# A change to a kernel

A Trainium2 kernel in raw Bass. Each change is traced through the code before it is run; then its result is given, and at the end why.

## The inputs

From the reference program:

~~~python
D_MODEL = 1024
BATCH = 1
SEQ = 512
DEPTH = 2
D_MIX = D_MODEL
SSD_HEADS = 8
SSD_HEAD_DIM = 64
SSD_WIDTH = SSD_HEADS * SSD_HEAD_DIM
SSD_GROUPS = 2
SSD_STATE = 128
SSD_CONV = 4
SSD_CHUNK = 128
SSD_CONV_DIM = SSD_WIDTH + 2 * SSD_GROUPS * SSD_STATE
MLA_HEADS = 4
MLA_Q_LORA = 256
MLA_KV_LORA = 128
MLA_NOPE = 64
MLA_ROPE = 32
MLA_V = 64
MLA_QK = MLA_NOPE + MLA_ROPE
MLA_WIDTH = MLA_HEADS * MLA_V
ROPE_BASE = 10000.0
MOBA_HEADS = 4
MOBA_HEAD_DIM = 64
MOBA_WIDTH = MOBA_HEADS * MOBA_HEAD_DIM
MOBA_BLOCK = 256
MOBA_TOPK = 3
Q_BLOCK = 128
REL_BUCKETS = 32
REL_MAX_DIST = 128
N_EXPERTS = 16
N_EXPERT_GROUPS = 4
EXPERTS_PER_GROUP = N_EXPERTS // N_EXPERT_GROUPS
TOPK_GROUPS = 1
TOPK_EXPERTS = 2
D_EXPERT = 512
EPS = 1e-6
IN_SIZES = (SSD_WIDTH, SSD_CONV_DIM, SSD_HEADS, MLA_Q_LORA, MLA_KV_LORA, MLA_ROPE, MOBA_WIDTH, MOBA_WIDTH, MOBA_WIDTH)
N_IN = sum(IN_SIZES)
kernel_name = "hybrid_ssd_mla_moba_moe_block"
~~~

The reference program's inputs, by name, type and shape:

~~~text
x: float32 [1, 512, 1024]
c: float32 [1, 1024]
ada_w: float32 [2, 1024, 6144]
ada_b: float32 [2, 6144]
norm_mix_g: float32 [2, 1024]
norm_ffn_g: float32 [2, 1024]
w_in: float32 [2, 1024, 2728]
ssd_conv_w: float32 [2, 4, 1024]
ssd_conv_b: float32 [2, 1024]
ssd_dt_bias: float32 [2, 8]
ssd_a_log: float32 [2, 8]
ssd_d: float32 [2, 8]
ssd_norm_g: float32 [2, 512]
mla_q_norm_g: float32 [2, 256]
mla_w_uq: float32 [2, 256, 384]
mla_kv_norm_g: float32 [2, 128]
mla_w_ukv: float32 [2, 128, 512]
mla_q_gain: float32 [2, 96]
mla_k_gain: float32 [2, 96]
mla_out_g: float32 [2, 256]
moba_q_gain: float32 [2, 64]
moba_k_gain: float32 [2, 64]
moba_out_g: float32 [2, 256]
rel_bias: float32 [32, 4]
w_out: float32 [2, 1024, 1024]
router_w: float32 [1024, 16]
router_bias: float32 [16]
moe_w_gate: float32 [2, 16, 1024, 512]
moe_w_up: float32 [2, 16, 1024, 512]
moe_w_down: float32 [2, 16, 512, 1024]
~~~

## The kernel

This version passes the check below. Parts that the changes do not touch are left out, as marked.

~~~python
from contextlib import ExitStack
import numpy as np
import concourse.bass as bass
from concourse import mybir
F32 = mybir.dt.float32
F32R = mybir.dt.float32r
I32 = mybir.dt.int32
ACT = mybir.ActivationFunctionType
ALU = mybir.AluOpType
AX = mybir.AxisListType
P = 128
S, D, DEPTH = 512, 1024, 2
T = S // P
# ... lines 14 to 73 left out
class Counted:
    def __init__(self, eng, sem):
        self.eng, self.sem, self.n = eng, sem, 0
    def __call__(self, ins):
        ins.then_inc(self.sem, 1)
        self.n += 1
        self.eng.wait_ge(self.sem, self.n)
def trunk(nc, A, out, cpack, bucket_oh, relv, hf_rows, y_rows, mod_rows):
    ctx = ExitStack()
    address = {}
    def sb(name, shape, dt=F32):
        address[name] = -(-nc.sbuf_base // 32) * 32
        return ctx.enter_context(nc.sbuf_tensor(name, shape, dt))
    sems = []
    def sem(name):
        sems.append(ctx.enter_context(nc.semaphore(name)))
        return sems[-1]
# ... lines 91 to 106 left out
    turn_mark = sb("turn_mark", [1, 1], I32)
# ... lines 108 to 170 left out
    chosen = view(0, 2 * T, D)
# ... lines 172 to 189 left out
    IN_ORDER = (3, 1, 2, 0, 4, 5)
    yL = view(6816, KD, S, of=work_r)
    out_hi = [biasm_r[:, :, :].rearrange("p a b -> p (a b)")] + [view(n, 2048, of=work_r) for n in (17600, 12288, 14336)]
    def hi_chunk(j, k):
        _, a0, _, buf = next(h for h in hi_parts if h[0] == j and h[1] <= k < h[2])
# ... lines 195 to 217 left out
    w12 = sv(824, 8).rearrange("p (a t) -> p a t", a=2)
# ... lines 219 to 261 left out
    zero_wr = sem("further_rows_zeroed")
    slot_ld = [sem(f"slot{n}_loaded") for n in range(6)]
    vch = sem("vector_step")
# ... lines 265 to 268 left out
    wo_ev = sem("w_out_block_out")
# ... lines 270 to 341 left out
    rt_ex = sem("router_exp_done")
    rt_rows = sem("router_rows_in_psum")
    both_dn = sem("choice_done")
    cmp_dn = sem("comparisons_done")
    rk_ps = sem("ranks_in_psum")
    pos_dn = sem("positions_done")
    sel_dn = sem("slot_selectors_done")
    tab_ps = sem("slot_table_in_psum")
    tab_sb = sem("slot_table_out")
    gat = [sem(f"tokens_gathered{n}") for n in range(2)]
    xt_ps = sem("expert_tokens_transposed")
    xt_ev = sem("expert_tokens_columns_out")
    xl_dn = sem("expert_tokens_low_done")
    w_hi = sem("weights_high_done")
    w_lo = sem("weights_low_done")
    d_hi = sem("down_weights_high_done")
    d_lo = sem("down_weights_low_done")
    hl_lo = sem("hidden_columns_low_done")
    gu_ps = sem("gate_up_in_psum")
    sil = sem("gate_silu_done")
    hid_dn = sem("hidden_done")
    ht_ps = sem("hidden_transposed")
    ht_ev = sem("hidden_columns_out")
    y_ps = sem("expert_out_in_psum")
    y_ev = sem("expert_out_scaled")
    yw = [sem(f"expert_out_stored{n}") for n in range(2)]
    turn = sem("further_tile_turn")
    ov_w = sem("further_weights_loaded")
    ov_g = sem("further_tokens_gathered")
    ov_xp = sem("further_tokens_transposed")
    ov_xe = sem("further_tokens_out")
    ov_gu = sem("further_gate_up_in_psum")
    ov_si = sem("further_silu_done")
    ov_hd = sem("further_hidden_done")
    ov_hp = sem("further_hidden_transposed")
    ov_he = sem("further_hidden_out")
    ov_yp = sem("further_out_in_psum")
    ov_ye = sem("further_out_scaled")
# ... lines 380 to 390 stand in the diff
        src = A["ada_w"][0:1, :, 512 * b:512 * b + 512].rearrange("l (k p) n -> p (l k) n", p=P)
        sp.dma_start(start_bufs[b].rearrange("p (k n) -> p k n", k=KD), src).then_inc(first_ada_ld[b], 16)
    def load_first_in(sp, layer):
        b, w = IN_ORDER[0], min(512, NIN - 512 * IN_ORDER[0])
        src = A["w_in"][bass.ds(layer, 1), :, 512 * b:512 * b + w].rearrange("l (k p) n -> p (l k) n", p=P)
        sp.dma_start(slots[1][:, 0:KD * w].rearrange("p (k n) -> p k n", k=KD), src
                     ).then_inc(next_in0, 16)
    def load_mix_gain(sp, layer):
        sp.dma_start(gain[:], A["norm_mix_g"][bass.ds(layer, 1)].broadcast_to([P, D])).then_inc(next_g, 16)
    first_raw, first_lo = slots[1], slots_r[1]
    first_hi = view(8192, 4096, of=work_r)
    def first_in_hi(a):
        a.wait_ge(next_in0, 16)
        for half in range(2):
            cols = slice(2048 * half, 2048 * half + 2048)
            a.activation(first_hi[:, cols], first_raw[:, cols], ACT.Copy).then_inc(in_w_hi, 1)
    def first_in_lo(v, half, highs):
        cols = slice(2048 * half, 2048 * half + 2048)
        v.wait_ge(in_w_hi, highs + half + 1)
        v.tensor_tensor(first_lo[:, cols], first_raw[:, cols], first_hi[:, cols].bitcast(F32), ALU.subtract
                        ).then_inc(in_w_lo, 1)
    def mix_gain(v):
        v.wait_ge(next_g, 16)
        v.scalar_tensor_tensor(mod[:, D:2 * D], mod[:, D:2 * D], 1.0, gain[:], ALU.add, ALU.mult)
    start_acc = [view(16384 + 512 * j, 512) for j in range(2)]
    one_hot = work[0:33, 12288:12932]
    bias_rows = view(13312, MH, 640)
    with nc.Block() as block:
        @block.sync
        def _(sp):
            sp.dma_start(cst[:], cpack).then_inc(par, 16)
            sp.dma_start(one_hot, bucket_oh).then_inc(slot_ld[2], 16)
            sp.dma_start(prow[0:KD, :], A["c"].rearrange("a (k p) -> (a k) p", p=P)).then_inc(modb_ld, 16)
            first_ada(sp, 0)
            first_ada(sp, 1)
            sp.dma_start(sml[0:32, 0:4], A["rel_bias"]).then_inc(gain_ld, 16)
            sp.dma_start(mod[:, 0:2 * D], A["ada_b"][0:1, 0:2 * D].broadcast_to([P, 2 * D])).then_inc(next_b, 16)
            first_ada(sp, 2)
            first_ada(sp, 3)
            load_mix_gain(sp, 0)
            load_first_in(sp, 0)
            sp.dma_start(x[:], A["x"].rearrange("a (t p) d -> p (a t) d", p=P)).then_inc(slot_ld[0], 16)
            sp.dma_start(rw[:], A["router_w"].rearrange("(p k) e -> p k e", p=P)).then_inc(slot_ld[0], 16)
            sp.dma_start(rbias[:], A["router_bias"].rearrange("(a e) -> a e", a=1).broadcast_to([P, NE])
                         ).then_inc(slot_ld[0], 16)
            sp.wait_ge(ach, 6)
            sp.dma_start(relv, bias_rows).then_inc(slot_ld[1], 16)
            sp.wait_ge(slot_ld[1], 16)
            sp.wait_ge(slot_ld[0], 48)
        @block.tensor
        def _(pe):
            def first_ada_block(b, bank):
                pe.wait_ge(first_ada_ld[b], 16)
                w = start_bufs[b].rearrange("p (k n) -> p k n", k=KD)
                for k in range(KD):
                    mm = pe.matmul(ps[bank][:, :], csil[:, k:k + 1].to_broadcast([P, P]), w[:, k, :],
                                   start=k == 0, stop=k == KD - 1)
                mm.then_inc(ada_ps, 1)
            def first_ada_total(j, bank):
                pe.wait_ge(ada_sm, KD * (j + 1))
                pe.matmul(ps[bank][:, :], ones, start_acc[j], start=True, stop=True).then_inc(ada_ps, 1)
            pe.wait_ge(par, 16)
            pe.wait_ge(modb_ld, 16)
            pe.transpose(ps[5][:, 0:KD], prow[0:KD, :], cst[0:KD, C_ID:C_ID + KD]).then_inc(acc_ps, 1)
            pe.wait_ge(ach, 1)
            first_ada_block(0, 6)
            pe.wait_ge(gain_ld, 16)
            pe.wait_ge(vch, 1)
            for h in range(MH):
                w = sml[0:33, h:h + 1].to_broadcast([33, P])
                pe.matmul(ps[h][:, :], w, one_hot[:, 0:512], start=True, stop=True)
                pe.matmul(ps[4][:, P * h:P * h + P], w, one_hot[:, 512:640], start=True, stop=True).then_inc(acc_ps, 1)
            first_ada_total(0, 7)
            first_ada_block(2, 5)
            pe.wait_ge(ach, 3)
            first_ada_total(1, 0)
        @block.vector
        def _(v):
            def first_ada_sum(j, b):
                acc, w = start_acc[j], start_bufs[b].rearrange("p (k n) -> p k n", k=KD)
                v.wait_ge(first_ada_ld[b], 16)
                for k in range(KD):
                    if k:
                        v.wait_ge(ada_sm, KD * j + k)
                        ins = v.scalar_tensor_tensor(acc, w[:, k, :], csil[:, k:k + 1], acc, ALU.mult, ALU.add)
                    else:
                        ins = v.tensor_scalar(acc, w[:, 0, :], csil[:, 0:1], None, ALU.mult)
                    ins.then_inc(ada_sm, 1)
            def first_ada_out(n, b, bank):
                v.wait_ge(ada_ps, n + 1)
                m_ = mod[:, 512 * b:512 * b + 512]
                v.tensor_tensor(m_, ps[bank][:, :], m_, ALU.add).then_inc(g_used, 1)
            v.wait_ge(slot_ld[2], 16)
            v.wait_ge(gain_ld, 16)
            v.tensor_copy(sml[32:33, 0:4], work[32:33, 12928:12932]).then_inc(vch, 1)
            v.wait_ge(par, 16)
            v.tensor_copy(ident16, ident)
            v.tensor_copy(negt16, negt)
            v.wait_ge(ach, 1)
            first_ada_sum(0, 1)
            v.wait_ge(next_b, 16)
            first_ada_out(0, 0, 6)
            first_ada_out(1, 1, 7)
            first_ada_sum(1, 3)
            first_ada_out(2, 2, 5)
            first_ada_out(3, 3, 0)
            v.wait_ge(g_used, 4)
            mix_gain(v)
            first_in_lo(v, 0, 0)
            first_in_lo(v, 1, 0)
        @block.scalar
        def _(a):
            a.wait_ge(acc_ps, 1)
            a.activation(csil[:], ps[5][:, 0:KD], ACT.Silu).then_inc(ach, 1)
            for h in range(MH):
                a.wait_ge(acc_ps, h + 2)
                a.activation(bias_rows[:, h, 0:512], ps[h][:, :], ACT.Copy).then_inc(ach, 1)
            a.activation(bias_rows[:, :, 512:640], ps[4][:, :].rearrange("p (h n) -> p h n", h=MH), ACT.Copy
                         ).then_inc(ach, 1)
            first_in_hi(a)
    nc.all_engine_barrier(sems_to_clear=all_sems)
# ... lines 512 to 570 left out
    with nc.Fori(0, DEPTH) as L:
        def at_layer(ap, names="a n"):
            return ap[bass.ds(L, 1)]
        with nc.Block() as block:
            def load_in(engine, i):
                b, w = IN_ORDER[i], in_width[IN_ORDER[i]]
                src = A["w_in"][bass.ds(L, 1), :, 512 * b:512 * b + w].rearrange("l (k p) n -> p (l k) n", p=P)
                engine.dma_start(slots[RING["in", b]][:, 0:KD * w].rearrange("p (k n) -> p k n", k=KD), src
                                 ).then_inc(slot_ld[RING["in", b]], 16)
            @block.sync
            def _(sp):
                def load_out(b):
                    sp.wait_ge(*read_by_pe("in", IN_ORDER[4 + b]))
                    src = A["w_out"][bass.ds(L, 1), :, 512 * b:512 * b + 512].rearrange("l (k p) n -> p (l k) n", p=P)
                    sp.dma_start(slots[RING["out", b]].rearrange("p (k n) -> p k n", k=KD), src
                                 ).then_inc(slot_ld[RING["out", b]], 16)
                def load_mla():
                    slot, loaded = slots[RING["mla", 0]], slot_ld[RING["mla", 0]]
                    src = A["mla_w_uq"][bass.ds(L, 1)].rearrange("l (k p) n -> p (l k) n", p=P)
                    sp.dma_start(slot[:, 0:768].rearrange("p (k n) -> p k n", k=2), src).then_inc(loaded, 16)
                    src = A["mla_w_ukv"][bass.ds(L, 1)].rearrange("l p n -> p (l n)")
                    sp.dma_start(slot[:, 768:1280], src).then_inc(loaded, 16)
                def load_ada(m, half):
                    layer, b = ada_block(m, L)
                    buf, loaded, _ = ada_piece(m, half)
# ... lines 596 to 598 left out
                def load_ada_bias(j, loaded):
                    layer, b = ada_block(4 * j, L)
# ... lines 601 to 607 left out
                rows = [(A["ssd_conv_w"][bass.ds(L, 1)].rearrange("l k (f p) -> (l k f) p", p=P), 0, 32, P),
                        (A["ssd_conv_b"][bass.ds(L, 1)].rearrange("l (f p) -> (l f) p", p=P), 32, 8, P),
                        (A["mla_q_norm_g"][bass.ds(L, 1)].rearrange("l (f p) -> (l f) p", p=P), 40, 2, P),
                        (A["mla_kv_norm_g"][bass.ds(L, 1)].rearrange("l (f p) -> (l f) p", p=P), 42, 1, P),
                        (A["ssd_norm_g"][bass.ds(L, 1)].rearrange("l (f p) -> (l f) p", p=P), 43, 4, P),
                        (A["mla_out_g"][bass.ds(L, 1)].rearrange("l (f p) -> (l f) p", p=P), 47, 2, P),
                        (A["moba_out_g"][bass.ds(L, 1)].rearrange("l (f p) -> (l f) p", p=P), 49, 2, P),
                        (A["mla_q_gain"][bass.ds(L, 1)], 51, 1, DQ), (A["mla_k_gain"][bass.ds(L, 1)], 52, 1, DQ),
                        (A["moba_q_gain"][bass.ds(L, 1)], 53, 1, HP), (A["moba_k_gain"][bass.ds(L, 1)], 54, 1, HP)]
                for src, r0, nr, w in rows:
                    sp.dma_start(prow[r0:r0 + nr, 0:w], src).then_inc(par, 16)
                for n, name in enumerate(("ssd_dt_bias", "ssd_a_log", "ssd_d")):
                    sp.dma_start(hpar[:, n, :], A[name][bass.ds(L, 1)].broadcast_to([P, NH])).then_inc(par, 16)
# ... lines 621 to 655 left out
                sp.dma_start(mod[:, 2 * D:4 * D], mod_rows[bass.ds(L, 1), 2 * D:4 * D].broadcast_to([P, 2 * D])
                             ).then_inc(modb_ld, 16)
                sp.wait_ge(pv_ps, 8 * T)
                sp.dma_start(mod[:, 4 * D:], mod_rows[bass.ds(L, 1), 4 * D:].broadcast_to([P, 2 * D])).then_inc(modb_ld, 16)
# ... lines 660 to 662 left out
                def load_expert(n, j, number):
                    w, k = ((w_gate, KD), (w_up, KD), (w_down, 4))[j]
                    sp.dma_start(slots[n].rearrange("p (k n) -> p k n", k=k),
                                 w[bass.ds(L * NE + number, 1)].rearrange("o p k n -> p (o k) n")
# ... lines 667 to 670 left out
                sp.dma_start(gain[:], A["norm_ffn_g"][bass.ds(L, 1)].broadcast_to([P, D])).then_inc(gain_ld, 16)
                sp.wait_ge(*read_by_pe("out", 0))
                load_expert(1, 1, 0)
                sp.wait_ge(wo_ev, 8)
# ... lines 675 to 698 left out
                load_first_in(sp, (L + 1) % DEPTH)
                sp.dma_start(mod[:, 0:2 * D], mod_rows[bass.ds(L + 1, 1), 0:2 * D].broadcast_to([P, 2 * D])
                             ).then_inc(next_b, 16)
                sp.wait_ge(y_ps, 2 * (NTL - 1))
                load_mix_gain(sp, (L + 1) % DEPTH)
                sp.wait_ge(next_b, 16)
                nov = sp.value_load(ctl[0:1, 0:1], min_val=0, max_val=NOV)
                with sp.If(nov > 1):
                    with sp.Fori(0, NOV - 1) as i:
                        with sp.If(nov > i + 1):
                            sp.wait_ge(turn, i + 1)
                            eid = sp.value_load(ctl[0:1, bass.ds(i + 2, 1)], min_val=0, max_val=NE - 1)
                            for j, (w, k) in enumerate(((w_gate, KD), (w_up, KD), (w_down, 4))):
                                sp.dma_start(FURTHER[j].rearrange("p (k n) -> p k n", k=k),
                                             w[bass.ds(L * NE + eid, 1)].rearrange("o p k n -> p (o k) n")
                                             ).then_inc(ov_w, 16)
            @block.tensor
            def _(pe):
                def bank_free(n):
                    if n >= 2:
                        kind = groups[n - 2][0]
                        pe.wait_ge({"in": win_ev, "out": wo_ev}[kind], out_before(n - 1, kind))
# ... lines 721 to 752 left out
                def keep_warm(count):
                    for _ in range(count):
# ... lines 755 to 758 left out
                for i, b in enumerate(IN_ORDER):
                    wd = in_width[b]
                    w_parts = [in_part(b, half) for half in range(2)]
                    for t in range(T):
# ... lines 763 to 766 left out
                        for k in range(KD):
# ... lines 768 to 771 left out
                            _, lo, hi = (ap.rearrange("p (k n) -> p k n", k=4)[:, k % 4, :] for ap in w_parts[k // 4])
# ... lines 773 to 881 left out
                def turn_k(h):
                    if h <= 4:
                        pe.wait_ge(q_sb, h + 1)
                    elif h == 5:
# ... lines 886 to 892 left out
                def scores(n):
# ... lines 894 to 900 left out
                    elif n > 4 * T:
                        pe.wait_ge(bm_cp, T)
                    elif n > 0:
# ... lines 904 to 906 left out
                def turn_p(n):
# ... lines 908 to 911 left out
                    elif n > 4 * T:
                        pe.wait_ge(seg_dn, 2 * T)
                    elif n > 0:
# ... lines 915 to 920 left out
                def pv(n):
# ... lines 922 to 925 left out
                    elif t == 0 and h == 5:
                        pe.wait_ge(y_dn, T)
                    elif t == 0 and h > 0:
# ... lines 929 to 1019 left out
                def out_products(b, t, ks, opens=False, closes=False):
                    n = group_no[("out", b, t)]
                    for k in ks:
                        if t == 0 and k % 4 in (0, 2):
                            pe.wait_ge(out_w_lo, 2 * b + k // 4 + 1)
                        _, lo, hi = (ap.rearrange("p (k n) -> p k n", k=4)[:, k % 4, :] for ap in out_part(b, k // 4))
# ... lines 1026 to 1084 left out
                def gate_up(e, odd, first=False):
                    pe.wait_ge(xl_dn, 2 * e + 2)
                    if not first:
# ... lines 1088 to 1102 left out
                def down(e, odd, first=False):
# ... lines 1104 to 1106 left out
                    if not first:
# ... lines 1108 to 1126 left out
                gate_up(0, 0, first=True)
                turn_x(1, 1)
                turn_h(0)
                for e in range(1, NTL):
# ... lines 1131 to 1133 left out
                    down(e - 1, (e - 1) % 2, first=e == 1)
# ... lines 1135 to 1141 left out
                with pe.If(nov > 1):
                    pe.wait_ge(y_ev, 2 * NTL)
                    with pe.Fori(0, NOV - 1) as i:
                        with pe.If(nov > i + 1):
                            for b in range(2):
                                for t in range(T):
                                    by_token(b, t).then_inc(cb_ps, 1)
                            pe.wait_ge(ov_x, i + 1)
                            pe.wait_ge(ov_g, 16 * i + 16)
                            for j in range(2):
                                for k in range(4):
                                    tr = pe.transpose(ps[2 + j][:, P * k:P * k + P],
                                                      xg[:, 1, P * (4 * j + k):P * (4 * j + k) + P], ident)
                            tr.then_inc(ov_xp, 1)
                            pe.wait_ge(ov_xe, i + 1)
                            pe.wait_ge(ov_w, 48 * i + 48)
                            for j in range(2):
                                w = FURTHER[j].rearrange("p (k n) -> p k n", k=KD)
                                for k in range(KD):
                                    mm = pe.matmul(ps[j][:, :], xeT[:, k, :], w[:, k, :], start=k == 0, stop=k == KD - 1)
                            mm.then_inc(ov_gu, 1)
                            pe.wait_ge(ov_hd, i + 1)
                            for k in range(4):
                                tr = pe.transpose(ps[4][:, P * k:P * k + P], hid[:, P * k:P * k + P], ident)
                            tr.then_inc(ov_hp, 1)
                            pe.wait_ge(ov_he, i + 1)
                            w = FURTHER[2].rearrange("p (k n) -> p k n", k=4)
                            for b in range(2):
                                for k in range(4):
                                    mm = pe.matmul(ps[6 + b][:, :], hT[:, k, :], w[:, k, 512 * b:512 * b + 512],
                                                   start=k == 0, stop=k == 3)
                            mm.then_inc(ov_yp, 1)
                            pe.wait_ge(ov_ye, i + 1)
                for b in range(2):
                    pe.wait_ge(y_ev, 2 * (NTL - 1) + b + 1)
                    for t in range(T):
                        by_token(b, t).then_inc(cb_ps, 1)
            @block.scalar
# ... lines 1180 to 1186 stand in the diff
                                 accum_out=ss_x[:, t:t + 1]).then_inc(xss, 1)
                def in_weights_hi(i):
                    if i:
                        a.wait_ge(*in_loaded(IN_ORDER[i]))
                    for half in range(2):
                        raw, _, hi = in_part(IN_ORDER[i], half)
                        if i == 1 and half == 0:
                            a.wait_ge(hrow_dn, 2)
                        if i == 2 and half == 0:
                            a.wait_ge(zero_wr, 16)
                        if i == 1 and half == 1:
                            a.wait_ge(hrow_dn, T)
                        a.activation(hi, raw, ACT.Copy).then_inc(in_w_hi, 1)
                def columns_out(base, t):
                    for j in range(2):
                        n = 2 * (base + t) + j
                        a.wait_ge(h_ps, n + 1)
                        a.activation((actT if base else actT_r)[:, 4 * j:4 * j + 4, P * t:P * t + P],
                                     h_bank(base, t, j)[:, :].rearrange("p (k n) -> p k n", k=4), ACT.Copy
                                     ).then_inc(h_ev, 1)
                def row_block_out(n, i, t):
                    c0 = 512 * IN_ORDER[i] - 1024
                    a.wait_ge(acc_ps, n + 1)
                    a.activation(proj[:, t, c0:c0 + in_width[IN_ORDER[i]]], ps[n % 2][:, 0:in_width[IN_ORDER[i]]],
                                 ACT.Copy).then_inc(win_ev, 1)
                for t in range(T):
                    if t == T - 1:
                        row_block_out(0, 0, 0)
                    x_squares(t, False)
                    columns_out(0, t)
                in_weights_hi(1)
                a.wait_ge(ach, step.n)
                def conv_silu(f):
                    a.wait_ge(conv_dn, f + 1)
                    a.wait_ge(pads, 2)
                    a.activation(xbcT[:, f, 3:3 + S], yt[:, f % 2, :], ACT.Silu).then_inc(silu_dn, 1)
                def ada_row_out(m, bank):
                    a.wait_ge(ada_ps, m + 1)
# ... lines 1225 to 1241 left out
                for i, b in enumerate(IN_ORDER):
                    for t in range(T):
# ... lines 1244 to 1247 left out
                        elif b == 0:
                            a.activation(proj[:, t, 0:512], ps[n % 2][:, :], ACT.Silu).then_inc(win_ev, 1)
                        elif n:
# ... lines 1251 to 1328 left out
                def out_weights_hi(b, half):
                    if half == 0:
                        a.wait_ge(*out_loaded(b))
                    raw, _, hi = out_part(b, half)
# ... lines 1333 to 1410 left out
                def weights_hi(e, odd, parts, first=False):
                    for m in parts:
                        j, k0, k1, buf = hi_parts[m]
                        if m % 2 == 0:
                            a.wait_ge(*expert_loaded(e, odd, j))
                            if not first:
# ... lines 1417 to 1419 left out
                for t in range(T):
# ... lines 1421 to 1423 left out
                    if t == T - 2:
                        weights_hi(0, 0, (0,), first=True)
# ... lines 1426 to 1431 left out
                weights_hi(0, 0, (1, 2, 3), first=True)
# ... lines 1433 to 1437 left out
                def silu(e, first=False):
                    a.wait_ge(gu_ps, 2 * e + 1)
                    if not first:
# ... lines 1441 to 1445 left out
                def down_hi(e, odd):
# ... lines 1447 to 1449 left out
                    elif e:
# ... lines 1451 to 1455 left out
                def expert_turn(e, odd, first=False):
                    silu(e, first)
# ... lines 1458 to 1463 left out
                for e in range(NTL - 1):
                    expert_turn(e, e % 2, first=e == 0)
# ... lines 1466 to 1472 left out
                with a.If(nov > 1):
                    with a.Fori(0, NOV - 1) as i:
                        with a.If(nov > i + 1):
# ... lines 1476 to 1483 left out
            @block.vector
            def _(v):
                step = Counted(v, vch)
# ... lines 1487 to 1499 left out
                        return
                    buf, loaded, count = ada_piece(m, k // 4)
                    if k % 4 == 0:
                        v.wait_ge(loaded, count)
                    w = buf[:, 512 * (k % 4):512 * (k % 4) + 512]
                    if k:
                        add(v.scalar_tensor_tensor(acc, w, csil[:, k:k + 1], acc, ALU.mult, ALU.add))
                    else:
                        if m >= 2:
                            v.wait_ge(ada_ps, m - 1)
                        add(v.tensor_scalar(acc, w, csil[:, 0:1], None, ALU.mult))
                def ada_sum(m):
                    for k in range(KD + 1):
                        ada_add(m, k)
                v.memset(prow[:], 0.0).then_inc(pads, 1)
                def w_out_add(t, b):
                    n = 2 * t + b
                    v.wait_ge(acc_ps, group_no[("out", b, t)] + 1)
                    x_ = x[:, t, 512 * b:512 * b + 512]
                    if n >= 2:
                        v.wait_ge(wo_ev, n - 1)
                    step(v.tensor_tensor(ws[:, n % 2, :], ps[group_no[("out", b, t)] % 2][:, :],
                                         mod[:, 2 * D + 512 * b:2 * D + 512 * b + 512], ALU.mult))
                    v.tensor_tensor(x_, x_, ws[:, n % 2, :], ALU.add).then_inc(wo_ev, 1)
                def h_low(t):
                    for j in range(2):
                        v.wait_ge(h_ev, 2 * t + j + 1)
                        v.tensor_tensor(hL[:, 4 * j:4 * j + 4, P * t:P * t + P],
                                        h_bank(0, t, j)[:, :].rearrange("p (k n) -> p k n", k=4),
                                        actT_r[:, 4 * j:4 * j + 4, P * t:P * t + P].bitcast(F32), ALU.subtract
                                        ).then_inc(hl_dn, 1)
                def in_weights_lo(i):
                    for half in range(2):
                        raw, lo, hi = in_part(IN_ORDER[i], half)
                        v.wait_ge(in_w_hi, 2 * i + half - 1)
                        v.tensor_tensor(lo, raw, hi.bitcast(F32), ALU.subtract).then_inc(in_w_lo, 1)
                def h_gain(n, scale):
                    g_ = mod[:, D * scale:D * scale + D]
                    v.wait_ge(gain_ld, 16 * (n - 1))
# ... lines 1539 to 1579 stand in the diff
                    g_ = h_gain(2, 4)
                    w_out_add(0, 0)
                    w_out_add(0, 1)
                    by_k = "p (q k) -> p k q"
                    for t in range(T):
                        if t < T - 1:
                            w_out_add(t + 1, 0)
                        v.wait_ge(wo_ev, 2 * t + 2)
                        if t:
                            v.wait_ge(hrow_dn, T + 2 * t)
                        step(v.tensor_tensor(h_scaled, x[:, t, :], g_, ALU.mult))
                        v.wait_ge(xrs, T + t + 1)
                        for j in range(2):
                            half = slice(4 * j, 4 * j + 4)
                            v.scalar_tensor_tensor(h_row(T, t).rearrange("p (k q) -> p k q", k=KD)[:, half, :],
                                                   h_scaled.rearrange(by_k, k=KD)[:, half, :], rs_x[:, t:t + 1],
                                                   mod[:, 3 * D:4 * D].rearrange(by_k, k=KD)[:, half, :],
# ... lines 1597 to 1610 stand in the diff
                v.wait_ge(pads, 2)
                def conv(f):
                    v.wait_ge(win_ev, T + f + 1)
                    if f >= 2:
                        v.wait_ge(silu_dn, f - 1)
                    y_ = yt[:, f % 2, :]
                    step(v.tensor_scalar(y_, xbcT[:, f, 3:3 + S], pcol[:, 24 + f:25 + f], pcol[:, 32 + f:33 + f],
                                         ALU.mult, ALU.add))
                    for k in (2, 1, 0):
                        ins = v.scalar_tensor_tensor(y_, xbcT[:, f, k:k + S], pcol[:, 8 * k + f:8 * k + f + 1], y_,
                                                     ALU.mult, ALU.add)
                        if k:
                            step(ins)
                        else:
                            ins.then_inc(conv_dn, 1)
                ada_sum(0)
                conv(0)
                conv(1)
                in_weights_lo(2)
                conv(2)
                conv(3)
                ada_sum(1)
                conv(4)
                conv(5)
                in_weights_lo(3)
                conv(6)
                conv(7)
                ada_sum(2)
                for k in range(5):
                    ada_add(3, k)
                in_weights_lo(4)
                for k in range(5, ADA_ADDS):
                    ada_add(3, k)
                ada_sum(4)
                v.wait_ge(par, 14 * 16)
                v.wait_ge(win_ev, 12)
                u3 = u.rearrange("p (t h) -> p t h", t=T)
                step(v.tensor_tensor(u3, proj[:, :, DT0:DT0 + NH], bc(hpar[:, 0:1, :], T, NH), ALU.add))
                v.scalar_tensor_tensor(au, u, -1.0, u, ALU.mult, ALU.max).then_inc(sp_u, 1)
# ... lines 1650 to 1740 left out
                def mla_squares(part):
# ... lines 1742 to 1745 left out
                    elif part == 1:
# ... lines 1747 to 1948 left out
                step(of_choice(w12.rearrange("p a t -> p (a t)"), bc(sc.unsqueeze(1), 2, T * NE)))
                step(v.tensor_tensor(wsum, w12[:, 0, :], w12[:, 1, :], ALU.add))
                step(v.reciprocal(wsum, wsum))
                step(v.tensor_tensor(w12, w12, bc(wsum.unsqueeze(1), 2, T), ALU.mult))
                over_a = oh_v.rearrange("p a n -> p (a n)")[:, 0:2 * T * NOV].rearrange("p (q n) -> p q n", q=2 * T)
                step(v.tensor_tensor(over_a, in_tile[:, :, NE:NE + NOV],
                                     bc(w12.rearrange("p a t -> p (a t)").unsqueeze(2), 2 * T, NOV), ALU.mult))
# ... lines 1956 to 1968 left out
                def hidden(e, first=False):
                    v.wait_ge(sil, e + 1)
                    v.wait_ge(gu_ps, 2 * e + 2)
                    if not first:
                        v.wait_ge(ht_ps, e)
                    v.tensor_tensor(hid, ps[1][:, :], sg, ALU.mult).then_inc(hid_dn, 1)
                def y_out(e, odd, first=False, halves=(0, 1)):
                    if not first:
# ... lines 1977 to 1987 left out
                def expert_turn(e, odd, first=False):
                    weights_lo(e + 1, 1 - odd, (0, 1))
                    hidden(e, first)
# ... lines 1991 to 2006 left out
                for e in range(NTL - 1):
                    expert_turn(e, e % 2, first=e == 0)
                    if e:
                        y_out(e - 1, (e - 1) % 2, first=e <= 2)
# ... lines 2011 to 2013 left out
                nov = v.value_load(ctl[0:1, 0:1], min_val=0, max_val=NOV)
                def slot_tokens(n):
                    v.tensor_tensor(over_hot, bc(cst[:, C_IOTA:C_IOTA + P].unsqueeze(1), T, P),
                                    bc(over_tok[:, n, :].unsqueeze(2), T, P), ALU.is_equal)
                def add_by_token(n, b, t):
                    x_ = x[:, t, 512 * b:512 * b + 512]
                    return v.scalar_tensor_tensor(x_, ps[2 * t + b][:, :], over_w[:, t, n:n + 1], x_, ALU.mult, ALU.add)
                hidden(NTL - 1)
                v.wait_ge(hid_dn, NTL)
                slot_tokens(0)
                down_lo(NTL - 1, (NTL - 1) % 2, (0, 1))
                y_out(NTL - 2, (NTL - 2) % 2)
                down_lo(NTL - 1, (NTL - 1) % 2, (2,))
                hidden_low(NTL - 1)
                e = NTL - 1
                first_in_lo(v, 0, 2 * (len(IN_ORDER) - 1))
                y_out(e, e % 2, halves=(0,))
                first_in_lo(v, 1, 2 * (len(IN_ORDER) - 1))
                y_out(e, e % 2, halves=(1,))
                v.wait_ge(next_b, 16)
                mix_gain(v)
                with v.If(nov > 1):
                    for n in range(1, NOV):
                        with v.If(nov > n):
                            for b in range(2):
                                for t in range(T):
                                    v.wait_ge(cb_ps, 2 * T * (n - 1) + T * b + t + 1)
                                    ins = add_by_token(n - 1, b, t)
                            ins.then_inc(ov_x, 1)
                            v.wait_ge(ov_si, n)
                            v.tensor_tensor(hid, ps[1][:, :], sg, ALU.mult).then_inc(ov_hd, 1)
                            v.wait_ge(ov_hd, n)
                            slot_tokens(n)
                            v.wait_ge(ov_x, n)
                            v.tensor_copy(over_w[:, :, 0:1], over_w[:, :, n:n + 1])
                            v.wait_ge(ov_yp, n)
                            v.tensor_tensor(ysb[:, 0, 0:512], ps[6][:, :], gf[:, 0:512], ALU.mult)
                            v.tensor_tensor(ysb[:, 0, 512:1024], ps[7][:, :], gf[:, 512:1024], ALU.mult).then_inc(ov_ye, 1)
                            v.wait_ge(cb_ps, 2 * T * (n + 1))
# ... lines 2053 to 2059 stand in the diff
                def rstd(dst, src, width, done):
                    step(g.tensor_scalar(dst, src, 1.0 / width, EPS, ALU.mult, ALU.add))
                    g.tensor_tensor(dst, dst, cst[:, C_HALF:C_HALF + 1].to_broadcast(list(dst.shape)), ALU.pow
                                    ).then_inc(done, 1)
                def gather_chosen():
                    for t in range(T):
                        for j in range(2):
                            g.indirect_dma_start(out=chosen[:, 2 * t + j, :], out_offset=None, in_=y_rows,
                                                 in_offset=bass.IndirectOffsetOnAxis(ap=pos_i[:, j, t:t + 1], axis=0)
                                                 ).then_inc(cg[t], 16)
                for t in range(T):
                    g.wait_ge(xss, t + 1)
                    rstd(rs_x[:, t:t + 1], ss_x[:, t:t + 1], D, xrs)
                step(g.memset(zeros, 0.0))
                y3_ = y_rows.rearrange("(p n) d -> p n d", n=NT)[:, NE:NT, :]
                g.dma_start(y3_.rearrange("p n (b m) -> p (n b) m", b=2),
                            zeros.unsqueeze(1).to_broadcast([P, 2 * (NT - NE), 512])).then_inc(zero_wr, 16)
                def store_ada_rows(j):
                    layer, b = (L, 4 + 4 * j) if j < 2 else (L + 1, 0)
                    g.wait_ge(ada_row, 4 * (j + 1))
                    dst = mod_rows[bass.ds(layer, 1), 512 * b:512 * b + 2048].rearrange("l (r n) -> (l r) n", r=4)
                    g.dma_start(dst, ada_rows(j)[0:P:32, :]).then_inc(row_st[j], 16)
                store_ada_rows(0)
                g.wait_ge(c_ss, 2 * T)
                rstd(rs_c[:, 0:4], ss_c[:, 0:4], 256, crs)
                rstd(rs_c[:, 4:8], ss_c[:, 4:8], 128, crs)
                g.wait_ge(hss, 1)
                rstd(rs_h[:, 32:64], ss_h[:, 32:64], HP, hrs)
                def skip(c):
                    g.wait_ge(xs_cp, c + 1)
                    if c > 0:
                        g.wait_ge(y_dn, c)
                    else:
                        g.wait_ge(h_ps, 2 * T)
                        g.wait_ge(par, 14 * 16)
                    g.tensor_tensor(xd.rearrange("p (h n) -> p h n", h=NH), xs[:, c % 2, :].rearrange("p (h n) -> p h n", h=NH),
                                    hpar[:, 2, :].unsqueeze(2).to_broadcast([P, NH, HP]), ALU.mult).then_inc(xd_dn, 1)
                kr = proj[:, :, KR0:KR0 + DR]
# ... lines 2098 to 2124 left out
                def rope(h):
# ... lines 2126 to 2135 left out
                    ins = g.tensor_tensor(x2, tc, td, ALU.add)
                    if h < MH:
                        step(ins)
                    else:
                        ins.then_inc(kr_dn, 1)
# ... lines 2141 to 2176 left out
                    g.tensor_scalar(y_, y_, rs_y[:, 12 + t:13 + t], None, ALU.mult).then_inc(yn_ssd, 1)
                g.wait_ge(yss, 2 * T)
                rstd(rs_y[:, 8:12], ss_y[:, 8:12], 256, yrs)
                store_ada_rows(2)
                hf = hf_rows.rearrange("(t p) d -> t p d", p=P)
                for t in range(T):
                    g.wait_ge(xss, T + t + 1)
                    rstd(rs_x[:, t:t + 1], ss_x[:, t:t + 1], D, xrs)
                    g.wait_ge(hrow_dn, T + 2 * (t + 1))
                    g.dma_start(hf[t], h_row(T, t)).then_inc(hf_wr, 16)
                g.wait_ge(hf_wr, 16 * T)
                g.wait_ge(tab_sb, 1)
                def gather(dst, col, sem_):
                    g.indirect_dma_start(out=dst, out_offset=None, in_=hf_rows,
                                         in_offset=bass.IndirectOffsetOnAxis(ap=col, axis=0)).then_inc(sem_, 16)
                yv = y_rows.rearrange("(p n) d -> n p d", n=NT)
                for e in range(NE + 4):
                    if e < NTL:
                        if e >= 2:
                            g.wait_ge(xt_ps, 2 * e - 2)
                        if e == NE:
                            g.wait_ge(tab_sb, 2)
                        gather(xg[:, e % 2, :], slot_idx[:, e:e + 1], gat[e % 2])
                    if e >= 4:
                        g.wait_ge(y_ev, 2 * (e - 4) + 2)
                        g.dma_start(yv[e - 4], ysb[:, e % 2, :]).then_inc(yw[e % 2], 16)
                g.wait_ge(pos_dn, 2)
                nov = g.value_load(ctl[0:1, 0:1], min_val=0, max_val=NOV)
                g.wait_ge(row_st[2], 16)
                g.wait_ge(xt_ev, 2 * NTL)
                g.wait_ge(gu_ps, 2 * (NTL - 1))
                with g.If(nov > 1):
                    g.wait_ge(y_ps, 2 * NTL)
                    g.memset(turn_mark[:], 0).then_inc(turn, 1)
                    for i in range(1, NOV):
                        with g.If(nov > i):
                            gather(xg[:, 1, :], slot_idx[:, NE + i:NE + i + 1], ov_g)
                            g.wait_ge(ov_ye, i)
# ... lines 2215 to 2238 stand in the diff
_INS = ["x", "c", "ada_w", "ada_b", "norm_mix_g", "norm_ffn_g", "w_in", "ssd_conv_w", "ssd_conv_b", "ssd_dt_bias",
        "ssd_a_log", "ssd_d", "ssd_norm_g", "mla_q_norm_g", "mla_w_uq", "mla_kv_norm_g", "mla_w_ukv", "mla_q_gain",
        "mla_k_gain", "mla_out_g", "moba_q_gain", "moba_k_gain", "moba_out_g", "rel_bias", "w_out", "router_w",
        "router_bias", "moe_w_gate", "moe_w_up", "moe_w_down"]
def kernel(**inputs):
    import concourse.bacc as _bacc
    from concourse.bass_utils import run_bass_kernel_spmd as _run
    nc = _bacc.Bacc("TRN2", target_bir_lowering=False, num_devices=1)
    arrays, aps = {}, {}
    for name in _INS:
        a = np.ascontiguousarray(inputs[name])
        arrays[f"in_{name}"] = a
        aps[name] = nc.dram_tensor(f"in_{name}", a.shape, mybir.dt.from_np(a.dtype), kind="ExternalInput").ap()
    cpack, bucket_oh = shape_constants()
    arrays["shape_constants"], arrays["bucket_one_hot"] = cpack, bucket_oh
    cp = nc.dram_tensor("shape_constants", cpack.shape, F32, kind="ExternalInput").ap()
    bo = nc.dram_tensor("bucket_one_hot", bucket_oh.shape, F32, kind="ExternalInput").ap()
    out = nc.dram_tensor("out", (1, S, D), F32, kind="ExternalOutput").ap()
    relv = nc.dram_tensor("bias_by_distance", (P, MH, 640), F32, kind="Internal").ap()
    hf_rows = nc.dram_tensor("ffn_rows", (S, D), F32, kind="Internal").ap()
    y_rows = nc.dram_tensor("expert_rows", (P * NT, D), F32, kind="Internal").ap()
    mod_rows = nc.dram_tensor("modulation_rows", (DEPTH + 1, 6 * D), F32, kind="Internal").ap()
    trunk(nc, aps, out, cp, bo, relv, hf_rows, y_rows, mod_rows)
    r = _run(nc, [arrays], core_ids=[0])
    return r.results[0]["out"]
~~~

## The check

Each version is built for the chip and then run in the instruction-level simulator with its race detector on. The run must end, and the outputs must be finite and agree with the reference within bounds. A version can fail by a data race, a semaphore race, a deadlock, NaN or inf, wrong values, a read of memory that it has not written, or a refusal by the build. The simulator fills memory that was never written with NaN and refuses most reads of bytes that still belong to an earlier tile.

## Change 1, to the kernel above

~~~diff
--- before.py
+++ after.py
@@ -380,11 +380,10 @@
     ov_x = sem("further_tiles_added")
     cb_ps = sem("over_tile_by_token_in_psum")
     cdn = sem("token_tile_combined")
+    cg = [sem(f"choices_gathered{n}") for n in range(T)]
     first, last = sems[0].num, sems[-1].num
     assert last - first == len(sems) - 1
-    cg = [sem(f"choices_gathered{n}") for n in range(T)]
-    all_sems = range(first, sems[-1].num + 1)
-    assert all_sems[-1] - first == len(sems) - 1
+    all_sems = range(first, last + 1)
     start_bufs = [slots[3], slots[4], actT[:, :, :].rearrange("p a b -> p (a b)"), slots[2]]
     FURTHER = (slots[0], actT[:, :, :].rearrange("p a b -> p (a b)"), slots[2])
     def first_ada(sp, b):
@@ -1180,7 +1179,8 @@
             def _(a):
                 step = Counted(a, ach)
                 def x_squares(t, after_w_out):
-                    a.wait_ge(*((wo_ev, 2 * t + 2) if after_w_out else (cdn, t + 1)))
+                    if after_w_out:
+                        a.wait_ge(wo_ev, 2 * t + 2)
                     if t:
                         a.wait_ge(xss, t + (T if after_w_out else 0))
                     a.activation(view(4096, D) if after_w_out else square, x[:, t, :], ACT.Square,
@@ -1539,41 +1539,18 @@
                     v.scalar_tensor_tensor(g_, g_, 1.0, gain[:], ALU.add, ALU.mult).then_inc(g_used, 1)
                     v.wait_ge(g_used, T + n - 1)
                     return g_
-                def mixer_rows(combine):
+                def mixer_rows():
                     g_ = mod[:, D:2 * D]
-                    def chosen_added(t, j):
-                        if combine:
-                            if j == 0:
-                                v.wait_ge(cg[t], 32)
-                            else:
-                                v.wait_ge(vch, step.n)
-                            ins = v.scalar_tensor_tensor(x[:, t, :], chosen[:, 2 * t + j, :], w12[:, j, t:t + 1],
-                                                         x[:, t, :], ALU.mult, ALU.add)
-                        elif j:
-                            ins = v.memset(turn_mark[:], 0)
-                        else:
-                            return
-                        if j:
-                            ins.then_inc(cdn, 1)
-                        else:
-                            step(ins)
-                    chosen_added(0, 0)
-                    chosen_added(0, 1)
                     for t in range(T):
-                        v.wait_ge(cdn, t + 1)
                         if t:
                             v.wait_ge(hrow_dn, t)
                         v.tensor_tensor(x_scaled, x[:, t, :], g_, ALU.mult).then_inc(g_used, 1)
-                        if t < T - 1:
-                            chosen_added(t + 1, 0)
                         v.wait_ge(xrs, t + 1)
                         v.wait_ge(g_used, t + 1)
                         if t >= 2:
                             v.wait_ge(h_ps, 2 * (t - 1))
                         v.scalar_tensor_tensor(h_row(0, t), x_scaled, rs_x[:, t:t + 1], mod[:, 0:D], ALU.mult, ALU.add
                                                ).then_inc(hrow_dn, 1)
-                        if t < T - 1:
-                            chosen_added(t + 1, 1)
                         h_low(t)
                 def ffn_rows():
                     v.wait_ge(modb_ld, 32)
@@ -1597,14 +1574,7 @@
                                                    ALU.mult, ALU.add).then_inc(hrow_dn, 1)
                         if t < T - 1:
                             w_out_add(t + 1, 1)
-                vch0 = step.n
-                with v.If(L > 0):
-                    mixer_rows(True)
-                vch1 = step.n
-                with v.If(L < 1):
-                    mixer_rows(False)
-                    v.memset(turn_mark[:], 0).then_inc(vch, vch1 - vch0)
-                    v.wait_ge(vch, vch1)
+                mixer_rows()
                 in_weights_lo(1)
                 v.wait_ge(pcol_sb, 1)
                 v.memset(xbcT[:, :, 0:3], 0.0).then_inc(pads, 1)
@@ -2053,7 +2023,14 @@
                 for b in range(2):
                     for t in range(T):
                         v.wait_ge(cb_ps, T * b + t + 1)
-                        add_by_token(0, b, t)
+                        ins = add_by_token(0, b, t)
+                ins.then_inc(cdn, 1)
+                for t in range(T):
+                    v.wait_ge(cg[t], 32)
+                    for j in range(2):
+                        v.wait_ge(cdn, 1 + 2 * t + j)
+                        v.scalar_tensor_tensor(x[:, t, :], chosen[:, 2 * t + j, :], w12[:, j, t:t + 1], x[:, t, :],
+                                               ALU.mult, ALU.add).then_inc(cdn, 1)
             @block.gpsimd
             def _(g):
                 step = Counted(g, gch)
@@ -2215,24 +2192,12 @@
                             g.memset(turn_mark[:], 0).then_inc(turn, 1)
                 g.wait_ge(yw[0], 8 * NE)
                 g.wait_ge(yw[1], 8 * NE)
-                g.sem_clear(range(cg[0].num, cg[-1].num + 1))
-                g.dma_reset(range(first, cg[-1].num + 1))
                 gather_chosen()
         nc.all_engine_barrier(sems_to_clear=range(first, last + 1))
     with nc.Block() as block:
-        @block.vector
-        def _(v):
-            for t in range(T):
-                v.wait_ge(cg[t], 32)
-                v.scalar_tensor_tensor(x[:, t, :], chosen[:, 2 * t, :], w12[:, 0, t:t + 1], x[:, t, :], ALU.mult, ALU.add
-                                       ).then_inc(vch, 1)
-                v.wait_ge(vch, t + 1)
-                v.scalar_tensor_tensor(x[:, t, :], chosen[:, 2 * t + 1, :], w12[:, 1, t:t + 1], x[:, t, :],
-                                       ALU.mult, ALU.add).then_inc(cdn, 1)
         @block.sync
         def _(sp):
             for t in range(T):
-                sp.wait_ge(cdn, t + 1)
                 sp.dma_start(out[0, P * t:P * t + P, :], x[:, t, :]).then_inc(par, 16)
             sp.wait_ge(par, 16 * T)
     ctx.close()
~~~

### Trace

1. The diff, hunk by hunk.
- Hunk 1: `cg` is allocated before `first, last`, so `last` becomes `cg[3].num`; `all_sems = range(first, last + 1)`.
- Hunk 2: `x_squares` on ScalarE loses the wait `(cdn, t + 1)` in the mixer case; touches `x`, `square`, `ss_x`, `xss`.
- Hunk 3: `mixer_rows` loses `combine`, `chosen_added`, the waits on `cg[t]`, `vch`, `cdn`, the increments of `cdn` and `vch`, and the `turn_mark` memsets.
- Hunk 4: the two `v.If(L ...)` branches become one call `mixer_rows()`; the balancing increment of `vch` goes.
- Hunk 5: at the end of the layer VectorE increments `cdn` on the last `add_by_token`, then adds `chosen` times `w12` into `x`, waiting on `cg[t]` and `cdn`.
- Hunk 6: GpSimd loses `sem_clear` of `cg` and `dma_reset`; the final vector block goes; SP loses its wait on `cdn` before the stores to `out`.

2. Semaphore range. `cg` is still the last allocation, so the numbers stay contiguous and `last - first == len(sems) - 1` holds. `all_sems` is the same set as before. The barrier `nc.all_engine_barrier(sems_to_clear=range(first, last + 1))` now clears `cg[0..3]` too. Question: can it clear them with a gather in flight? Each `cg[t]` takes two DMAs (j = 0, 1) of 16, total 32, and `v.wait_ge(cg[t], 32)` stands on VectorE before the barrier for t = 0..3. The clear therefore follows all eight completions.

3. Removed `sem_clear` and `dma_reset`. The `sem_clear` zeroed `cg` because the barrier left it out. Now `cg` is 0 at L = 0 through `all_sems` and at L = 1 through the loop barrier. The Trainium skill does not say what `dma_reset` does. On the printed lines it stood directly after the manual clear and before gathers that crossed the barrier; both the manual clear and the crossing are gone. Semaphores of GpSimd DMAs such as `zero_wr`, `hf_wr`, `gat` and `yw` are incremented each trip and waited from zero, and the barrier's range covers them. What the builder does at that clear is not visible, and the verdict does not rest on it.

4. Counts of `cdn`. With the mixer increments removed, `cdn` is 0 until the layer's end.
- The last `add_by_token` (b = 1, t = 3): 1.
- t = 0: j = 0 waits 1, gives 2; j = 1 waits 2, gives 3.
- t = 2: waits 5 and 6, gives 7.
- t = 3: waits 7 and 8, gives 9.
Only VectorE increments it, and each wait equals the total issued so far, so no other increment can meet it. No printed waiter on `cdn` remains elsewhere.

5. The eight `add_by_token` writes against the new reads of `x`. Only the last carries the increment. Question: is `x[:, 0, 0:512]`, written by the first of the eight, complete when `cdn` reaches 1? The Trainium skill, "PSUM — Partial Sum Buffer", states that the VectorE queue is strict FIFO and that an increment attached to an instruction fires at its completion. The Trainium skill, "VectorE: DVE Perf Modes", warns that a same-engine read-after-write can read stale data, and states that a semaphore or one intervening instruction removes it. The directly preceding writer (b = 1, t = 3) is covered by `v.wait_ge(cdn, 1 + 2 * t + j)` with value 1; the seven earlier writers have both that wait and intervening instructions. The two adds to one `x[:, t, :]` are separated by the wait at j = 1.

6. `chosen` and `w12`. `chosen[:, 2t + j, :]` is written by `gather_chosen` in the same trip and read after the full count of 32; two DMAs share `cg[t]`, but no partial count is waited for. `w12` is written by `step(v.tensor_tensor(w12, w12, ...))`, which waits on `vch` for itself. The operand form equals the removed block's: SBUF inputs, fp32, a [128, 1] scalar. The gathers are issued at the same point as before, so their writes meet no new neighbour. The reads now end before the barrier, ahead of any reuse of `view(0, 2 * T, D)` in the next layer.

7. Deadlock. VectorE now waits at its end for `gather_chosen`. GpSimd reaches it after `yw[0]`, `yw[1]` at `8 * NE` = 128 and earlier waits on `y_ev`, `pos_dn`, `ov_ye`. The VectorE lines that feed those (`y_out`, the `nov` branches) precede the new code. GpSimd waits on nothing that the new adds produce, so no cycle forms.

8. `cb_ps` waits. With further tiles the count is already 8 or more at the final loop, and `v.wait_ge(cb_ps, 2 * T * (n + 1))` in the branch covers the last round. The lines are unchanged; only an increment is attached.

9. Waits removed at the start of the layer. ScalarE's `x_squares(t, False)` reads `x` with no wait. At L = 0, `x` is loaded before `sp.wait_ge(slot_ld[0], 48)` and the first barrier. At L = 1, the last writer is the add at t = 3, j = 1, before the loop barrier, with no wait on `cdn` = 9. The barrier's code is not printed. It clears `cdn`, `vch` and the rest, which requires pending increments to have landed; the old code also left the eight `add_by_token` writes unwaited at this barrier and read `x` straight after it. The old `cdn` wait also held ScalarE's write of `square` behind the reads of `chosen`, in case the two overlap; those reads now precede the barrier. The definition of `square` is left out. At L = 0 the old wait only followed a memset of `turn_mark`, so ScalarE's start was already free of data dependences. `ss_x` and `rs_x` stay ordered by `xss` and `xrs`.

10. `x_scaled` in `mixer_rows`. Trip t writes it after `v.wait_ge(hrow_dn, t)`, which is the previous reader's increment; the reader waits `g_used >= t + 1`. `g_used` reaches 4 = T, matching `T + n - 1` in `h_gain`. `hrow_dn` reaches 4. Both counts are unchanged.

11. `vch` and `step.n`. The old code counted 4 steps in the combine branch and balanced them in the other. Now neither exists, and `step.n` tracks the semaphore in straight-line code. An absolute wait on `vch` by another engine inside the loop would shift by 4; none is printed, and the left-out lines are not guessed at.

12. Final block. The stores read `x[:, t, :]` after the barrier of L = 1; `par` was cleared there and `sp.wait_ge(par, 16 * T)` = 64 matches four DMAs. Values: each layer gets `x += chosen * w12` once, after the overflow adds and before the next use, the same order of sums as before. L = 0 no longer needs a special case.

13. Weighing. No fault is certain or shown possible on the printed lines. The riskiest new access is the read of `x[:, t, :]` after `add_by_token`, closed by `v.wait_ge(cdn, 1 + 2 * t + j)`; next come the reads of `x` after the barrier and the clear of `cg`, closed by `v.wait_ge(cg[t], 32)`. The residual doubt is the removed `dma_reset`. The version is expected to pass.

Verdict before the run: it passes the check (chance of passing: 84 in 100).

### Result

The version failed with a semaphore race.

~~~text
SemaphoreRace: Pool (I-7370) drains, which waits for semaphore $121 further_rows_zeroed to reach 32, the software DGE's count for the DMAs it queued on it, but the semaphore is at 16 after being decremented or cleared without a dma_reset: on hardware Pool is still waiting (dma_reset the semaphore before clearing it).
~~~

## Trying a fix

The message says that Pool drains expecting `further_rows_zeroed` at 32, while the semaphore stands at 16. GpSimd's store of `zeros` adds 16 to `zero_wr` once a layer, so after two layers the software DGE counts 32. The barrier at the end of L = 0 clears the semaphore but not that count, so L = 1 brings the semaphore only to 16. Hunk 6 set this off by removing `g.dma_reset(...)`. `hf_wr`, `row_st`, `gat`, `yw`, `ov_g` and now `cg` have the same slip. By the message, a repair is to reset all of them each layer before the barrier clears them. The old place, before `gather_chosen()`, would leave the counts of `cg` standing at a clear. The reset therefore belongs after the gathers, once VectorE has consumed them; `cdn` at 1 + 2 * 4 = 9 shows that.

~~~diff
--- before.py
+++ after.py
@@ -2194,4 +2194,6 @@
                 g.wait_ge(yw[1], 8 * NE)
                 gather_chosen()
+                g.wait_ge(cdn, 1 + 2 * T)
+                g.dma_reset(range(first, last + 1))
         nc.all_engine_barrier(sems_to_clear=range(first, last + 1))
     with nc.Block() as block:
~~~

Each layer's software counts are dropped before the barrier clears their semaphores, so the drain at L = 1 no longer meets a count that includes L = 0. The new wait equals the total of `cdn`, and VectorE waits for nothing from GpSimd after the gathers, so no deadlock forms. Each `cg[t]` is waited for at 32 before its adds, hence before the reset. The risk is a second fault behind the first, most likely in the unwaited adds at the barrier. Chance of passing: 87 in 100.

The patched version passed the check.

The run confirms that a reset in each layer, after the gathers and before the clear, satisfies the check; it was not run on a chip. The patch cures the fault and keeps the moved adds. "The unwaited adds at the barrier" is false of the patched version: GpSimd waits for the last one at `cdn` 9. That wait asks for more than the gathers' completion, but only the reset and the barrier follow it. Waits on `cg[t]` would be another form, and the need for either wait was not tested alone.

## Why change 1 failed

The rule comes from the message: the software DGE's count of increments due on a semaphore survives a plain clear, so the message asks for a `dma_reset` before the clear. In the passing kernel `g.dma_reset(range(first, cg[-1].num + 1))` dropped the counts of all the loop's semaphores on every trip. It stood before the barrier's clear of `first` to `last`. For `cg` it stood directly after the `sem_clear` and before the next gathers, and that order passed the check too. By the message, Pool would still be waiting on hardware, a hang; a chip was not run.

The trace in hindsight. Step 3 went wrong. It tied `dma_reset` to `cg`: "both the manual clear and the crossing are gone". The printed arguments differ: `sem_clear` covered only `cg[0]` to `cg[-1]`, while `dma_reset` began at `first`. A reset meant for `cg` alone would have had the short range.

The step then named `zero_wr` and said that "the barrier's range covers them", which assumes that a clear does the work of `dma_reset`. The passing code ran both over these semaphores on every trip, which pointed to separate jobs. "The verdict does not rest on it" was false: the pass forecast rested on that assumption. Step 13 listed the removal only as "residual doubt" and ranked accesses already closed by waits above it.

Step 2 is incomplete: the wait on `cg[t]` orders the clear after the gathers but says nothing of GpSimd's count. The `cdn` counts of step 4 (1 to 9) recount correctly, and the patched version showed no second fault.

To carry over. When a change deletes a `dma_reset` in a loop whose barrier clears semaphores, compare its range with the clear beside it and list every semaphore in it that a GpSimd DMA increments. Each one that is cleared and reused on the next trip still needs a reset on every trip. The place that the message names is before the clear.
